# A change to a kernel

A Trainium2 kernel in Tile. Each change is traced through the code before it is run; then its result is given, and at the end why.

## The inputs

From the reference program:

~~~python
D_MODEL = 1024
BATCH = 1
SEQ = 2048
DEPTH = 1
D_PLE = 256
GRID_W = 64
D_NA = D_MODEL // 2
NA_HEADS = 8
NA_HEAD_DIM = D_NA // NA_HEADS
NA_WIN_H = 8
NA_WIN_W = 16
NA_QBLOCK_W = 16
NA_KBLOCK_W = 32
NA_BIAS_H = 2 * NA_WIN_H - 1
NA_BIAS_W = 2 * NA_WIN_W - 1
D_ML = D_MODEL - D_NA
ML_HEADS = 4
ML_HEAD_DIM = D_ML // ML_HEADS
ML_CONV = 5
ML_CHUNK = 128
N_GATES = 4 * ML_HEADS
D_IN = 3 * D_NA + 4 * D_ML + N_GATES
D_MIX = D_NA + D_ML
N_GROUPS = 4
EXPERTS_PER_GROUP = 8
N_EXPERTS = N_GROUPS * EXPERTS_PER_GROUP
TOP_K = 2
D_EXPERT = 512
MOE_BLOCK = 128
EPS = 1e-6
NEG_INF = -1e30
kernel_name = 'hybrid_na2d_mlstm_hmoe_encoder'
_drawn_inputs = setup_inputs
def setup_inputs(seed: int = 0) -> dict:
    key = jax.random.key(seed)
    ks = jax.random.split(key, 26)
    f32 = jnp.float32
    def nrm(k, shape, scale):
        return jax.random.normal(k, shape, f32) * scale
    def gain(k, shape):
        return 1.0 + nrm(k, shape, 0.02)
    f_bias = jnp.linspace(3.0, 6.0, ML_HEADS, dtype=f32)
    b_gate = jnp.concatenate([
        nrm(ks[2], (DEPTH, ML_HEADS), 0.1),
        f_bias + nrm(ks[3], (DEPTH, ML_HEADS), 0.1),
        nrm(ks[4], (DEPTH, ML_HEADS), 0.1),
        f_bias + nrm(ks[5], (DEPTH, ML_HEADS), 0.1)], axis=-1)
    return {
        'x': nrm(ks[0], (BATCH, SEQ, D_MODEL), 1.0),
        'p': nrm(ks[1], (DEPTH, BATCH, SEQ, D_PLE), 1.0),
        'w_in': nrm(ks[6], (DEPTH, D_MODEL, D_IN), D_MODEL ** -0.5),
        'b_gate': b_gate,
        'conv_w': nrm(ks[7], (DEPTH, ML_CONV, 2 * D_ML), ML_CONV ** -0.5),
        'conv_b': nrm(ks[8], (DEPTH, 2 * D_ML), 0.02),
        'rpb': nrm(ks[9], (DEPTH, NA_HEADS, NA_BIAS_H, NA_BIAS_W), 0.1),
        'g_na': gain(ks[10], (DEPTH, D_NA)),
        'g_ml': gain(ks[11], (DEPTH, D_ML)),
        'w_out': nrm(ks[12], (DEPTH, D_MIX, D_MODEL), D_MIX ** -0.5),
        'g_mix': gain(ks[13], (DEPTH, D_MODEL)),
        'g_moe': gain(ks[14], (DEPTH, D_MODEL)),
        'w_route_group': nrm(ks[15], (DEPTH, D_MODEL, N_GROUPS), D_MODEL ** -0.5),
        'b_route_group': nrm(ks[16], (DEPTH, N_GROUPS), 0.01),
        'w_route_expert': nrm(ks[17], (DEPTH, D_MODEL, N_EXPERTS), D_MODEL ** -0.5),
        'b_route_expert': nrm(ks[18], (DEPTH, N_EXPERTS), 0.01),
        'w_exp_gate': nrm(ks[19], (DEPTH, N_EXPERTS, D_MODEL, D_EXPERT), D_MODEL ** -0.5),
        'w_exp_up': nrm(ks[20], (DEPTH, N_EXPERTS, D_MODEL, D_EXPERT), D_MODEL ** -0.5),
        'w_exp_down': nrm(ks[21], (DEPTH, N_EXPERTS, D_EXPERT, D_MODEL), D_EXPERT ** -0.5),
        'g_ple': gain(ks[22], (DEPTH, D_MODEL)),
        'w_ple': nrm(ks[23], (DEPTH, D_PLE, D_MODEL), D_PLE ** -0.5),
        'w_ple_gate': nrm(ks[24], (DEPTH, D_MODEL, D_MODEL), D_MODEL ** -0.5),
        'g_final': gain(ks[25], (D_MODEL,)),
    }
def setup_inputs(seed=0):
    import zlib
    import numpy as np
    out = dict(_drawn_inputs(seed))
    spreads = {}
    factors = {'conv_b': 5.146,
     'g_na': 8.677,
     'g_ml': 16.028,
     'b_route_group': 29.642,
     'b_route_expert': 15.853,
     'g_ple': 64.0,
     'g_final': 7.855,
     'g_moe': 4.965}
    for name, (base, spread) in spreads.items():
        noise = np.random.default_rng([zlib.crc32(name.encode()), seed]).standard_normal(out[name].shape)
        drawn = base * np.exp(spread * noise) if base else spread * noise
        out[name] = jnp.asarray(drawn.astype(out[name].dtype))
    for name, factor in factors.items():
        out[name] = (out[name] * factor).astype(out[name].dtype)
    return out
~~~

## The kernel

This version passes the check below. Parts that the changes do not touch are left out, as marked.

~~~python
import math
from contextlib import ExitStack
import concourse.bass as bass
import concourse.tile as tile
from concourse import mybir
from concourse._compat import with_exitstack
F32 = mybir.dt.float32
R32 = mybir.dt.float32r
BF16 = mybir.dt.bfloat16
I32 = mybir.dt.int32
AF = mybir.ActivationFunctionType
OP = mybir.AluOpType
AX = mybir.AxisListType
PSUM = bass.MemoryType.PSUM
DRAM = bass.MemoryType.DRAM
S = 2048
D = 1024
EPS = 1e-6
NEG = -1e30
CONV = 5
def bcast_rows(ap, n, parts=128, off=0):
    return bass.AP(tensor=ap.tensor, offset=ap.offset + off, ap=[[0, parts], [1, n]])
# ... lines 23 to 29 left out
):
# ... lines 31 to 34 left out
    dpool = ctx.enter_context(tc.tile_pool(name="scratch", bufs=1, space=DRAM))
    cpool = ctx.enter_context(tc.tile_pool(name="consts", bufs=1))
    q_s = dpool.tile([8, 128, S], F32, name="q_s")
    kh_s = dpool.tile([8, 64, S], F32, name="kh_s")
    kl_s = dpool.tile([8, 64, S], F32, name="kl_s")
    v_s = dpool.tile([S, 512], F32, name="v_s")
    qk_s = dpool.tile([1024, S], F32, name="qk_s")
    vm_s = dpool.tile([S, 512], F32, name="vm_s")
    so_s = dpool.tile([S, 512], F32, name="so_s")
    N2, N3 = 10, 3
    NB = 32 + N2 + N3
    NOV = 26
    NT = NB + NOV
    y_s = dpool.tile([2 * S + NT * 128, D], F32, name="y_s")
    ji = cpool.tile([128, 128], I32, name="ji")
    nc.gpsimd.iota(ji, pattern=[[1, 128]], base=0, channel_multiplier=-1)
    ident = cpool.tile([128, 128], F32, name="ident")
    nc.vector.tensor_scalar(ident, ji, 0.0, None, op0=OP.is_equal)
    bg = cpool.tile([128, 16], F32, name="bg")
    nc.sync.dma_start(bg, bcast_rows(b_gate, 16))
    g_i = cpool.tile([128, 2, 4, 16], F32, name="g_i")
    g_f = cpool.tile([128, 2, 4, 16], F32, name="g_f")
    def tok(c):
        return slice(c * 128, c * 128 + 128)
    def rsqrt(pool, ss, n, w):
        v = pool.tile([128, w], F32, name="rs_v")
        nc.vector.tensor_scalar(v, ss, -0.5 / n, -0.5 * EPS, op0=OP.mult, op1=OP.add)
        ri = pool.tile([128, w], I32, name="rs_i")
        nc.vector.tensor_scalar(ri, v.bitcast(I32), 0x7fffffff, 1, op0=OP.bitwise_and, op1=OP.logical_shift_right)
        nc.vector.tensor_scalar(ri, ri, -1, 0x5f3759df - (1 << 22), op0=OP.mult, op1=OP.add)
        r = pool.tile([128, w], F32, name="rs_r")
        t = pool.tile([128, w], F32, name="rs_t")
# ... lines 67 to 76 left out
    def rms_scale(pool, src, n, sq):
        ss = pool.tile([128, 1], F32, name="ss")
        nc.scalar.activation(sq, src, AF.Square, accum_out=ss)
        return rsqrt(pool, ss, n, 1)
    def split(hi, lo, src, sc=1.0):
        nc.scalar.activation(hi, src, AF.Copy, scale=sc)
        if sc == 1.0:
            nc.vector.tensor_tensor(lo, src, hi.bitcast(F32), op=OP.subtract)
        else:
            nc.vector.scalar_tensor_tensor(lo, src, sc, hi.bitcast(F32), op0=OP.mult, op1=OP.subtract)
    def sb(stack, name, bufs, side=None):
        return stack.enter_context(tc.tile_pool(name=name, bufs=bufs, side=side, reuse_waits="tile"))
    def psb(stack, name, bufs, side=None):
        return stack.enter_context(tc.tile_pool(name=name, bufs=bufs, space=PSUM, side=side, reuse_waits="tile"))
    RW = 1088
    rp_s = dpool.tile([8, 128, RW], F32, name="rp_s")
    yn_s = dpool.tile([S, 512], F32, name="yn_s")
    nm_s = dpool.tile([128, 128], F32, name="nm_s")
    wi_s = dpool.tile([128, 128], F32, name="wi_s")
    kn_s = dpool.tile([S, 512], F32, name="kn_s")
    cb_s = dpool.tile([16, 128, 516], F32, name="cb_s")
    h_s = dpool.tile([S, D], F32, name="h_s")
    t_s = dpool.tile([S, D], F32, name="t_s")
    ple_s = dpool.tile([S, D], F32, name="ple_s")
    KC0 = (0, 8, 24, 32)
    CT = (0, 1, 1, 2)
    RB = ((0, 0, 12, 0), (8, 4, 16, -4), (16, 12, 16, -4), (24, 20, 12, -4))
    u_c = cpool.tile([128, 8, 16], F32, name="u_c")
    ws_c = cpool.tile([128, 8, 16], F32, name="ws_c")
    gd_c = cpool.tile([128, 8, 16], F32, name="gd_c")
    dcb = cpool.tile([128, 8, 16], F32, name="dcb")
    logit = cpool.tile([128, 16, 36], F32, name="logit")
    rev = cpool.tile([128, 128], F32, name="rev")
    ones = cpool.tile([128, 128], F32, name="ones")
    def gate_prep(gp, gps):
        j2 = gp.tile([128, 128], I32, name="j2", tag="g_b")
# ... lines 113 to 115 left out
        def T(nm, tag=None):
            return gp.tile([128, 128], F32, name=nm, tag=tag or nm)
        def P(shape):
            return gps.tile(shape, F32, name="gps", tag="mm")
        def local(src, nm):
            ps = P([128, 128])
            v = src.rearrange("p d h c -> p (d h c)")
            nc.tensor.matmul(ps[0:64], v[:, 0:64], ident, start=True, stop=True)
            nc.tensor.matmul(ps[64:128], v[:, 64:128], rev, start=True, stop=True)
            t = T(nm)
            nc.vector.tensor_copy(t, ps)
            return t
# ... lines 128 to 132 left out
        nc.scalar.activation(e, e, AF.Exp, scale=-1.0)
# ... lines 134 to 150 left out
        cm = gp.tile([128, 1], F32, name="g_cm")
# ... lines 152 to 158 left out
        row = gp.tile([1, 2, 8, 16], F32, name="g_row")
        nc.vector.tensor_copy(row.rearrange("p a b c -> p a (b c)"), pr)
        mrow = gp.tile([1, 8, 17], F32, name="g_mr")
# ... lines 162 to 164 left out
        mp_ = gp.tile([1, 8, 16], F32, name="g_mp")
# ... lines 166 to 170 left out
        mc = gp.tile([128, 1], F32, name="g_mc")
        nc.vector.tensor_copy(mc, pc)
        M = T("g_M", "g_e")
# ... lines 174 to 182 left out
        nc.scalar.activation(gd, gd, AF.Exp, scale=-1.0)
# ... lines 184 to 190 left out
        def turned(src):
            ps = P([128, 128])
            nc.tensor.transpose(ps, src, ident)
            t = gp.tile([128, 128], F32, name="g_t", bufs=2)
            nc.vector.tensor_copy(t, ps)
            return t
# ... lines 197 to 211 left out
    def na_phase(wk, psc):
        v_r = v_s.rearrange("(r c) d -> r c d", c=64)
        qhs, kls = [], []
        for i in range(2):
            qhs.append(wk.tile([128, 512], R32, name=f"qh{i}", bufs=1))
            kls.append(wk.tile([128, 1280], R32, name=f"kl{i}", bufs=1))
            nc.gpsimd.dma_start(qhs[i][64:128, :], na_hot[i])
        gna = wk.tile([128, 512], F32, name="gna", bufs=1)
# ... lines 220 to 223 left out
        def prep(u):
# ... lines 225 to 229 left out
            if h % 4 == 0 and j == 0:
                vL = []
                for rg in range(5):
                    r_ = K0 + 4 * rg
                    vL.append([])
                    for cb in range(4):
                        t = wk.tile([128, 256], F32, name="vL", tag="vL", bufs=22)
# ... lines 237 to 240 left out
            if h % 4 == 0:
                cur["o"] = dict(cur["o"])
                cur["o"][j] = wk.tile([128, 4, 256], F32, name="o_all", bufs=3)
            if j == 0:
                kd = wk.tile([128, 1280], R32, name="kd")
# ... lines 246 to 251 left out
                bt = wk.tile([128, 528], F32, name="bt")
# ... lines 253 to 256 left out
            qt = wk.tile([128, 512], R32, name="qt")
# ... lines 258 to 260 left out
            mn = wk.tile([128, 4], F32, name="mn", bufs=3)
            sm = wk.tile([128, 4], F32, name="sm", bufs=3)
            return cur["k"] + (cur["v"], cur["o"][j], qt, qh, mn, sm)
        def score(u, cb, t):
# ... lines 265 to 271 left out
            sc = psc.tile([128, 512], F32, name="sc")
# ... lines 273 to 276 left out
            pt = wk.tile([128, 512], F32, name="pt", tag="pt", bufs=3)
# ... lines 278 to 283 left out
        def turn_p(u, cb, pt):
            pr, hg, h, j = units[u]
            nch = RB[pr * 2 + j][2] // 4
            tp = psc.tile([128, 4, 128], F32, name="tp")
            for c in range(nch):
                nc.tensor.transpose(tp[:, c, :], pt[:, c * 128:(c + 1) * 128], ident)
            pT = wk.tile([128, 4, 128], F32, name="pT")
            if cb % 2:
                nc.vector.tensor_copy(pT[:, :nch, :], tp[:, :nch, :])
            else:
                nc.scalar.activation(pT[:, :nch, :], tp[:, :nch, :], AF.Copy)
            return pT
        def weigh_v(u, cb, pT, t, po):
# ... lines 297 to 305 left out
            if cb == 3:
                rs = wk.tile([128, 4, 1], F32, name="rs")
# ... lines 308 to 311 left out
        def steps():
            T = {0: prep(0)}
            P, Q, O = {}, {}, {}
            n = len(units) * 4
            for i in range(n + 2):
# ... lines 317 to 325 left out
                if 2 <= i:
                    u, cb = divmod(i - 2, 4)
                    if cb == 0:
                        O[u] = psc.tile([128, 4, 64], F32, name="po", bufs=1)
# ... lines 330 to 332 left out
        def finish(o_all, r0, hg):
            ss = wk.tile([128, 4, 4], F32, name="ss_o")
            for cp in range(2):
                sq = wk.tile([128, 8, 64], F32, name="sq_o", tag="pt", bufs=3)
# ... lines 337 to 350 left out
    FILL = 8 * 512
    def drain(g):
        for _ in g:
            pass
    def pull(g, n=1):
        for _ in range(n):
            if next(g, self_) is self_:
                return False
        return True
    self_ = object()
    wo = ExitStack()
    na = ExitStack()
    with ExitStack() as ph:
        apool = sb(ph, "a_act", 2)
        epool = sb(ph, "a_ev", 2)
        pmm = psb(ph, "a_mm", 3)
        gml = epool.tile([128, 512], F32, name="gml", bufs=1)
        cw = epool.tile([128, CONV, 8], F32, name="cw", bufs=1)
        cb_ = epool.tile([128, 8], F32, name="cb_", bufs=1)
        tail = epool.tile([128, 8, 4], F32, name="tail", bufs=1)
        wpools = []
        def load_w(c0, w, sc=1.0):
            wpool = wpools[-1]
            pieces = []
            for k0 in range(0, 8, 2):
                raw = wpool.tile([128, 2, w], F32, name="w_raw", tag="w_raw", bufs=3)
                nc.sync.dma_start(raw, w_in[k0 * 128:(k0 + 2) * 128, c0:c0 + w].rearrange("(k p) c -> p k c", p=128))
                hi = wpool.tile([128, 2, w], R32, name="w_hi", tag="w_hi")
                lo = wpool.tile([128, 2, w], R32, name="w_lo", tag="w_lo")
                split(hi, lo, raw, sc)
                pieces.append((hi, lo))
            return pieces
        aT = {}
        def norm_block(xpool, ptp, b):
            hi = apool.tile([128, 8, 512], R32, name="a_hi", tag="a_hi")
            lo = apool.tile([128, 8, 512], R32, name="a_lo", tag="a_lo")
            aT[b] = (hi, lo)
            for t in range(4):
                r0 = b * 512 + t * 128
                xt = xpool.tile([128, D], F32, name="xt")
                nc.sync.dma_start(xt, x[r0:r0 + 128, :])
                xn = xpool.tile([128, D], F32, name="xn")
                r = rms_scale(xpool, xt, D, xn)
                nc.vector.scalar_tensor_tensor(xn, xt, r, gm, op0=OP.mult, op1=OP.mult)
                for k0 in (0, 4):
                    tp = ptp.tile([128, 4, 128], F32, name="tp")
# ... lines 397 to 399 left out
        def group(ps, pairs):
            n = len(pairs)
            cols, c = 0, ps.shape[1]
            for i, (l_, r_) in enumerate(pairs):
                nc.tensor.matmul(ps, l_, r_, start=(i == 0), stop=(i == n - 1))
                cols += c
                if cols >= FILL and i < n - 1:
                    cols = 0
                    yield
        def col_group(W, ct, b):
            hi, lo = aT[b]
            ps = pmm.tile([128, 512], F32, name="mm")
            sl = slice(ct * 128, ct * 128 + 128)
            pairs = []
            for k in range(8):
                wh, wl = (w_[:, k % 2, sl] for w_ in W[k // 2])
                pairs += [(wh, hi[:, k, :]), (wh, lo[:, k, :]), (wl, hi[:, k, :])]
            yield from group(ps, pairs)
            return ps
        def row_group(W, w, b, t):
            hi, lo = aT[b]
            ps = pmm.tile([128, 512], F32, name="mm")
            sl = slice(t * 128, t * 128 + 128)
            pairs = []
            for k in range(8):
                wh, wl = (w_[:, k % 2, :w] for w_ in W[k // 2])
                pairs += [(hi[:, k, sl], wh), (hi[:, k, sl], wl), (lo[:, k, sl], wh)]
            yield from group(ps[:, :w], pairs)
            return ps
        def do_qk(W, u, b, pool, is_k):
            for ct in range(2):
                h0 = u * 4 + ct * 2
                ps = yield from col_group(W, ct, b)
                eh = pool.tile([128, 512], R32, name="eh")
                el = pool.tile([128, 512], R32, name="el")
# ... lines 435 to 447 left out
        def do_v(W, u, b):
            for t in range(4):
                ps = yield from row_group(W, 256, b, t)
                ev = epool.tile([128, 512], F32, name="ev")
                nc.scalar.activation(ev[:, :256], ps[:, :256], AF.Copy)
                r0 = b * 512 + t * 128
                nc.scalar.dma_start(v_s[r0:r0 + 128, u * 256:u * 256 + 256], ev[:, :256])
                yield
        def do_vog(W, u, b):
            c0 = u * 260
            for t in range(4):
                ps = yield from row_group(W, 260, b, t)
                ev = epool.tile([128, 512], F32, name="ev")
# ... lines 461 to 479 left out
        def do_mqk(W, u, b):
            for ct in range(2):
                c = u * 2 + ct
                z = epool.tile([128, 520], F32, name="z")
# ... lines 484 to 496 left out
                acc = epool.tile([128, 520], F32, name="acc")
# ... lines 498 to 509 left out
        with ExitStack() as p0:
# ... lines 511 to 513 left out
            gm = xpool.tile([128, D], F32, name="gm", bufs=1)
            nc.sync.dma_start(gm, bcast_rows(g_mix, D))
            def unit(kind, u):
                if kind == "q":
                    return load_w(u * 256, 256, 0.125), lambda W, b: do_qk(W, u, b, xpool, False)
                if kind == "k":
                    return load_w(512 + u * 256, 256), lambda W, b: do_qk(W, u, b, xpool, True)
                if kind == "v":
                    return load_w(1024 + u * 256, 256), lambda W, b: do_v(W, u, b)
                if kind == "g":
                    return load_w(2560 + u * 260, 260), lambda W, b: do_vog(W, u, b)
                return load_w(1536 + u * 256, 256), lambda W, b: do_mqk(W, u, b)
            def run(units, blocks):
                us = [unit(*u) for u in units]
                for b in blocks:
                    for W, f in us:
                        drain(f(W, b))
            def late(units, blocks):
                us = [unit(*units[0])]
                for i in range(len(units)):
                    if i + 1 < len(units):
                        us.append(unit(*units[i + 1]))
                    W, f = us[i]
                    for b in blocks:
                        yield from f(W, b)
# ... lines 539 to 547 left out
            rt = xpool.tile([8, 26, 32], F32, name="xt")
# ... lines 549 to 567 left out
        nas = na_phase(sb(na, "n_w", 2, "right"), psb(na, "n_sc", 2, "right"))
        with tc.manual_schedule(engines={mybir.EngineType.PE}):
            fill = late([("g", 3), ("g", 0), ("g", 1), ("g", 2)] + [("m", u) for u in (2, 3, 0, 1)], (2, 3))
            gate = gate_prep(gw, pmm)
            n = 0
            while pull(fill):
                pull(nas)
                if n >= 20:
                    pull(gate)
                n += 1
            drain(gate)
    if stop <= 2:
        return
    with ExitStack() as ph:
        lc = sb(ph, "l_c", 1)
        lw = sb(ph, "l_w", 2)
        pqk = psb(ph, "l_qk", 1)
        pst = psb(ph, "l_st", 2)
        mk = []
        for d, op in ((0, OP.is_lt), (1, OP.is_gt)):
            m = lc.tile([128, 1, 128], F32, name=f"mk{d}")
            nc.vector.tensor_scalar(m[:, 0, :], ji, 0.0, NEG, op0=op, op1=OP.mult)
            mk.append(m.to_broadcast([128, 4, 128]))
        gmo = lc.tile([128, D], F32, name="gmo")
        nc.sync.dma_start(gmo, bcast_rows(g_moe, D))
        wr = lc.tile([128, 8, 36], F32, name="wr")
# ... lines 594 to 596 left out
        def load_vm(c):
            v1 = lw.tile([128, 4, 129], F32, name="v1")
            nc.sync.dma_start(v1[:, :, 0:128], vm_s[tok(c), :].rearrange("p (h e) -> p h e", h=4))
            nc.vector.memset(v1[:, :, 128:129], 1.0)
            return v1
        def weigh(d, cc, v1):
            vw = lw.tile([128, 4, 129], F32, name="vw")
            wv = ws_c[:, d * 4:d * 4 + 4, cc:cc + 1]
            nc.gpsimd.tensor_tensor(vw, v1, wv.to_broadcast([128, 4, 129]), op=OP.mult)
            return vw
        def new_state(d, cc, C, Cn, kn, vw, hps=(0, 1)):
            for hp in hps:
                st = pst.tile([128, 2, 129], F32, name="st")
                for j in range(2):
                    h = hp * 2 + j
                    nc.tensor.matmul(st[:, j, :], kn[:, h, :], vw[:, h, :], start=True, stop=True)
                for j in range(2):
                    h = hp * 2 + j
                    nc.vector.scalar_tensor_tensor(Cn[:, h, :], C[:, h, :], dcb[:, d * 4 + h, cc:cc + 1], st[:, j, :],
                                                   op0=OP.mult, op1=OP.add)
        def state():
            return lw.tile([128, 4, 129], F32, name="Cn", tag="C", bufs=3)
        def zero_state():
            C = state()
            nc.vector.memset(C, 0.0)
            return C
        def back_load(c):
            kT = lw.tile([128, 4, 128], F32, name="kT")
            nc.sync.dma_start(kT, qv[:, 4:8, tok(c)])
            return kT, load_vm(c)
        def back_turn(c, kT):
            ps = pqk.tile([128, 4, 128], F32, name="qk")
            for h in range(4):
                nc.tensor.transpose(ps[:, h, :], kT[:, h, :], ident)
            kn = lw.tile([128, 4, 128], F32, name="kn")
            nc.scalar.activation(kn, ps, AF.Copy)
            nc.scalar.dma_start(kn_s[tok(c), :], kn.rearrange("p h e -> p (h e)"))
            return kn
        with tc.manual_schedule(engines={mybir.EngineType.PE}):
            C = zero_state()
            ld = {15: back_load(15)}
            kn = back_turn(15, ld[15][0])
            for c in range(15, -1, -1):
                pull(nas)
                nc.gpsimd.dma_start(cb_s[c], C.rearrange("p h e -> p (h e)"))
                if c:
                    ld[c - 1] = back_load(c - 1)
                    vw = weigh(1, 15 - c, ld[c][1])
                    kn2 = back_turn(c - 1, ld[c - 1][0])
                    pull(nas)
                    Cn = state()
                    new_state(1, 15 - c, C, Cn, kn, vw)
                    C, kn = Cn, kn2
            drain(nas)
        na.close()
        wopool = sb(wo, "wo", 2, "right")
        his, los = [], []
        for k in range(8):
            raw = lw.tile([128, D], F32, name="wo_raw", bufs=3)
            nc.sync.dma_start(raw, w_out[0, k * 128:(k + 1) * 128, :])
            hi = wopool.tile([128, D], R32, name="wo_hi", bufs=8)
            lo = wopool.tile([128, D], R32, name="wo_lo", bufs=8)
            split(hi, lo, raw)
            his.append(hi)
            los.append(lo)
        pnd = psb(ph, "l_nd", 2)
        pmm = psb(ph, "l_mm", 3)
        def scores(c):
            qT = lw.tile([128, 4, 128], F32, name="qT")
            nc.sync.dma_start(qT, qv[:, 0:4, tok(c)])
            kT = lw.tile([128, 4, 128], F32, name="kT")
            nc.sync.dma_start(kT, qv[:, 4:8, tok(c)])
            qk = pqk.tile([128, 4, 128], F32, name="qk")
            for h in range(4):
                nc.tensor.matmul(qk[:, h, :], kT[:, h, :], qT[:, h, :], start=True, stop=True)
            out_ = []
            for d in range(2):
                cc = c if d == 0 else 15 - c
                bc = lw.tile([128, 4, 128], F32, name="bc")
                nc.sync.dma_start(bc, bass.AP(tensor=nm_s.tensor, offset=nm_s.offset + (d * 64 + cc) * 128,
                                              ap=[[0, 128], [2048, 4], [1, 128]]))
                qw = lw.tile([128, 4, 128], F32, name="qw", bufs=4)
                nc.sync.dma_start(qw, bass.AP(tensor=wi_s.tensor, offset=wi_s.offset + (d * 64 + cc) * 128,
                                              ap=[[0, 128], [2048, 4], [1, 128]]))
                nc.gpsimd.tensor_tensor(bc, bc, mk[d], op=OP.add)
                nc.gpsimd.tensor_tensor(qw, qw, qT, op=OP.mult)
                E = lw.tile([128, 4, 128], F32, name="E", bufs=4)
                for h in range(4):
                    nc.scalar.activation(E[:, h, :], bc[:, h, :], AF.Exp, bias=u_c[:, d * 4 + h, cc:cc + 1])
                nc.vector.tensor_tensor(E, qk, E, op=OP.mult)
                out_.append((E, qw))
            v1 = load_vm(c)
            Cb = lw.tile([128, 4, 129], F32, name="Cb")
            nc.sync.dma_start(Cb, cb_s[c].rearrange("p (h e) -> p h e", h=4))
            kn = lw.tile([128, 4, 128], F32, name="kn")
            nc.sync.dma_start(kn, kn_s[tok(c), :].rearrange("p (h e) -> p h e", h=4))
            so = lw.tile([128, 4, 128], F32, name="so")
            nc.sync.dma_start(so, so_s[tok(c), :].rearrange("p (h e) -> p h e", h=4))
            return out_, v1, Cb, kn, so
        def mix(c, d, hf, Eq, v1, Cd):
            cc = c if d == 0 else 15 - c
            E, qw = Eq
            dn = lw.tile([128, 4], F32, name="dn")
            for hp_ in range(2):
                nd = pnd.tile([128, 2, 129], F32, name="nd", tag="nd")
                for j in range(2):
                    h = hp_ * 2 + j
                    nc.tensor.matmul(nd[:, j, :], E[:, h, :], v1[:, h, :], start=True, stop=False)
                    nc.tensor.matmul(nd[:, j, :], qw[:, h, :], Cd[:, h, :], start=False, stop=True)
                dv = dn[:, hp_ * 2:hp_ * 2 + 2]
                gv = gd_c[:, d * 4 + hp_ * 2:d * 4 + hp_ * 2 + 2, cc]
                nc.vector.scalar_tensor_tensor(dv, nd[:, :, 128], -1.0, gv, op0=OP.mult, op1=OP.max)
                nc.vector.tensor_tensor(dv, nd[:, :, 128], dv, op=OP.max)
                nc.vector.reciprocal(dv, dv)
                for j in range(2):
                    h = hp_ * 2 + j
                    src = nd[:, j, 0:128]
                    if d == 0:
                        nc.scalar.activation(hf[:, h, :], src, AF.Copy, scale=dn[:, h:h + 1])
                    else:
                        nc.vector.scalar_tensor_tensor(hf[:, h, :], src, dn[:, h:h + 1], hf[:, h, :],
                                                       op0=OP.mult, op1=OP.add)
        def head_norm(hf, so):
            ss = lw.tile([128, 4], F32, name="ss_m")
            sq = lw.tile([128, 128], F32, name="sq_m", bufs=1)
            for h in range(4):
                nc.scalar.activation(sq, hf[:, h, :], AF.Square, accum_out=ss[:, h:h + 1])
            r = rsqrt(lw, ss, 128, 4)
            for h in range(4):
                nc.vector.scalar_tensor_tensor(hf[:, h, :], hf[:, h, :], r[:, h:h + 1], so[:, h, :],
                                               op0=OP.mult, op1=OP.mult)
        def turn(c, hf):
            yn = lw.tile([128, 512], F32, name="yn")
            nc.sync.dma_start(yn, yn_s[tok(c), :])
            yh = lw.tile([128, 8, 128], R32, name="yh")
            yl = lw.tile([128, 8, 128], R32, name="yl")
            for k0 in (0, 4):
                ty = pmm.tile([128, 4, 128], F32, name="mm")
                for j in range(4):
                    src = yn[:, j * 128:j * 128 + 128] if k0 == 0 else hf[:, j, :]
                    nc.tensor.transpose(ty[:, j, :], src, ident)
                split(yh[:, k0:k0 + 4, :], yl[:, k0:k0 + 4, :], ty)
            return yh, yl
        def project(c2, yh, yl, hx):
            ps = pmm.tile([128, 512], F32, name="mm")
            cs = slice(c2 * 512, c2 * 512 + 512)
            m = 0
            for k in range(8):
                for a_, w_ in ((yh, his[k]), (yh, los[k]), (yl, his[k])):
                    nc.tensor.matmul(ps, a_[:, k, :], w_[:, cs], start=(m == 0), stop=(m == 23))
                    m += 1
            nc.vector.tensor_tensor(hx[:, cs], ps, hx[:, cs], op=OP.add)
        def norm_t(c, hx):
            nc.gpsimd.dma_start(h_s[tok(c), :], hx)
            tn = lw.tile([128, D], F32, name="tn")
            r = rms_scale(lw, hx, D, tn)
            nc.vector.scalar_tensor_tensor(tn, hx, r, gmo, op0=OP.mult, op1=OP.mult)
            nc.gpsimd.dma_start(t_s[tok(c), :], tn)
            return tn
        def turn_t(tn):
            tT = lw.tile([128, 8, 128], F32, name="tT", bufs=1)
            for k0 in (0, 4):
                tp = pmm.tile([128, 4, 128], F32, name="mm")
                for k in range(4):
                    nc.tensor.transpose(tp[:, k, :], tn[:, (k0 + k) * 128:(k0 + k + 1) * 128], ident)
                nc.scalar.activation(tT[:, k0:k0 + 4, :], tp, AF.Copy)
            return tT
        def route(c, tT):
            lg = pmm.tile([128, 36], F32, name="mm")
            for k in range(8):
                nc.tensor.matmul(lg, tT[:, k, :], wr[:, k, :], start=(k == 0), stop=(k == 7))
            nc.vector.tensor_copy(logit[:, c, :], lg)
        C = zero_state()
        s0, s1, s2, s3 = {}, {}, {}, {}
        with tc.manual_schedule(engines={mybir.EngineType.PE}):
            for i in range(20):
                c1, c2, c3, c4 = i - 1, i - 2, i - 3, i - 4
                if 0 <= c1 < 16:
                    Eqs, v1, Cb, kn, so = s0.pop(c1)
                    hf = lw.tile([128, 4, 128], F32, name="hf")
                    if c1 < 15:
                        vw = weigh(0, c1, v1)
                        Cn = state()
                        new_state(0, c1, C, Cn, kn, vw, (0,))
                    mix(c1, 0, hf, Eqs[0], v1, C)
                    if c1 < 15:
                        new_state(0, c1, C, Cn, kn, vw, (1,))
                        C = Cn
                    mix(c1, 1, hf, Eqs[1], v1, Cb)
                    head_norm(hf, so)
                    s1[c1] = hf
                if 0 <= c2 < 16:
                    s2[c2] = turn(c2, s1.pop(c2))
                if 0 <= c3 < 16:
                    yh, yl = s2.pop(c3)
                    hx = lw.tile([128, D], F32, name="hx")
                    nc.sync.dma_start(hx, x[tok(c3), :])
                    project(0, yh, yl, hx)
                if 0 <= c4 < 16:
                    tT = turn_t(s3.pop(c4))
                if i < 16:
                    s0[i] = scores(i)
                if 0 <= c3 < 16:
                    project(1, yh, yl, hx)
                    s3[c3] = norm_t(c3, hx)
                if 0 <= c4 < 16:
                    route(c4, tT)
    wo.close()
    if stop <= 3:
        return
    w1 = cpool.tile([128, 16], F32, name="w1")
    w2 = cpool.tile([128, 16], F32, name="w2")
    idx = cpool.tile([128, NT], I32, name="idx")
    dst = cpool.tile([128, NT], I32, name="dst")
    eid = cpool.tile([1, 32], I32, name="eid")
    oid = cpool.tile([1, NOV], I32, name="oid")
    novr = cpool.tile([1, 1], I32, name="novr")
    with ExitStack() as ph:
        pp = sb(ph, "p_w", 2, "right")
        pps = psb(ph, "p_ps", 2)
        rp = sb(ph, "r_w", 1, "right")
        rps = psb(ph, "r_ps", 1)
        def rt3(nm, n=32):
            return rp.tile([128, 16, n], F32, name=nm)
        def b3(ap, n):
            return ap.rearrange("p (c o) -> p c o", o=1).to_broadcast([128, 16, n])
        def be(ap, n=32):
            return ap.rearrange("p (o e) -> p o e", o=1).to_broadcast([128, 16, n])
        def tt(o, a, b_, op):
            nc.vector.tensor_tensor(o, a, b_, op=op)
        br = rp.tile([128, 36], F32, name="br")
        nc.sync.dma_start(br[:, 0:4], bcast_rows(b_route_group, 4))
        nc.sync.dma_start(br[:, 4:36], bcast_rows(b_route_expert, 32))
        io = rp.tile([128, 128], F32, name="io")
        nc.gpsimd.iota(io, pattern=[[1, 128]], base=0, channel_multiplier=0, allow_small_or_imprecise_dtypes=True)
        vcol = rp.tile([128, 32], F32, name="vcol")
        nc.gpsimd.iota(vcol, pattern=[[128, 32]], base=1, channel_multiplier=1, allow_small_or_imprecise_dtypes=True)
        dump = rp.tile([128, NT], F32, name="dump")
        nc.gpsimd.iota(dump, pattern=[[128, NT]], base=2 * S + 1, channel_multiplier=1,
                       allow_small_or_imprecise_dtypes=True)
        tri = rp.tile([128, 128], BF16, name="tri")
        nc.vector.tensor_scalar(tri, ji, 0.0, None, op0=OP.is_gt)
        oneb = rp.tile([128, 128], BF16, name="oneb")
# ... lines 840 to 844 left out
        def red(nm, src, op):
            o = rp.tile([128, 16], F32, name=nm)
            nc.vector.tensor_reduce(o, src, axis=AX.X, op=op)
            return o
        def first_max(nm, src, n):
            m = red(nm + "m", src, OP.max)
            eq = rt3(nm + "e", n)
            tt(eq, src, b3(m, n), OP.is_lt)
            nc.vector.scalar_tensor_tensor(eq, eq, 1000.0, be(io[:, 0:n], n), op0=OP.mult, op1=OP.add)
            ix = red(nm + "i", eq, OP.min)
            tt(eq, be(io[:, 0:n], n), b3(ix, n), OP.is_equal)
            return m, eq
# ... lines 857 to 868 left out
        oh = rp.tile([128, 16, 32], BF16, name="oh")
# ... lines 870 to 884 left out
        px = rps.tile([128, 16, 32], F32, name="px")
        nc.tensor.matmul(px.rearrange("p c e -> p (c e)"), tri, ohv, start=True, stop=True)
        tb = rps.tile([128, 16, 32], F32, name="tb")
        nc.tensor.matmul(tb.rearrange("p c e -> p (c e)"), oneb, ohv, start=True, stop=True)
        pre = rp.tile([128, 17, 32], F32, name="pre")
# ... lines 890 to 895 left out
        def r1(nm):
            return rp.tile([128, 32], F32, name=nm)
        key = r1("key")
        nc.vector.scalar_tensor_tensor(key, cnt, 32.0, io[:, 0:32], op0=OP.mult, op1=OP.subtract)
        cmpm = rp.tile([128, 32, 32], F32, name="cmpm")
# ... lines 901 to 918 left out
        ovi = rp.tile([128, 32], I32, name="ovi")
# ... lines 920 to 935 left out
        ecol = rp.tile([32, 2], F32, name="ecol")
# ... lines 937 to 939 left out
        def by_rank(col, row, op, hi_, o_):
            pc = rps.tile([32, 32], F32, name="pc")
            nc.tensor.matmul(pc[:, 0:1], row[0:1, :], ones[0:1, 0:1], start=True, stop=True)
            rc = rp.tile([32, 1], F32, name="rc", bufs=2)
            nc.vector.tensor_copy(rc, pc[:, 0:1])
            em = rp.tile([32, 32], F32, name="em", bufs=2)
            nc.vector.tensor_scalar(em, io[0:32, 0:32], rc, None, op0=op)
            pe_ = rps.tile([32, 32], F32, name="pc")
            nc.tensor.matmul(pe_[0:1, :], ecol[:, col:col + 1], em, start=True, stop=True)
            nc.vector.tensor_scalar(o_, pe_[0:1, 0:hi_], 31.0, None, op0=OP.min)
# ... lines 950 to 952 left out
        pix = rps.tile([128, NT], F32, name="pix")
        n = 0
        iom = io[:, 0:NT]
        for kk, o_ in enumerate((oh1, oh2)):
            tt(o_, o_, sl, OP.mult)
            sf = red(f"sf{kk}", o_, OP.add)
            bi = rp.tile([128, 16], I32, name=f"bi{kk}")
            nc.vector.tensor_copy(bi, sf)
            nc.vector.tensor_scalar(bi, bi, 7, None, op0=OP.arith_shift_right)
            bf = rp.tile([128, 16], F32, name=f"bf{kk}")
            nc.vector.tensor_copy(bf, bi)
            of = rp.tile([128, 16], F32, name=f"of{kk}")
            nc.vector.scalar_tensor_tensor(of, bf, -128.0, sf, op0=OP.mult, op1=OP.add)
            for c in range(16):
                oo = rp.tile([128, 128], F32, name="oo", bufs=3)
                nc.gpsimd.tensor_scalar(oo, io, of[:, c:c + 1], None, op0=OP.is_equal)
                ob = rp.tile([128, NT], F32, name="ob", bufs=3)
# ... lines 970 to 973 left out
        ixs = rp.tile([128, NT], F32, name="ixs")
# ... lines 975 to 980 left out
        wpr = pp.tile([128, 2, D], F32, name="wpr", bufs=1)
        nc.sync.dma_start(wpr, w_ple[0].rearrange("(k p) c -> p k c", p=128))
        wph = pp.tile([128, 2, D], R32, name="wph", bufs=1)
        wpl = pp.tile([128, 2, D], R32, name="wpl", bufs=1)
        split(wph, wpl, wpr)
        for c in range(16):
            pt = pp.tile([128, 256], F32, name="pt_p")
            nc.sync.dma_start(pt, p[0, 0, tok(c), :])
            tp = pps.tile([128, 2, 128], F32, name="ptp")
            for k in range(2):
                nc.tensor.transpose(tp[:, k, :], pt[:, k * 128:k * 128 + 128], ident)
            th = pp.tile([128, 2, 128], R32, name="pth")
            tl = pp.tile([128, 2, 128], R32, name="ptl")
            split(th, tl, tp)
            po = pp.tile([128, D], F32, name="po_p")
            for c2 in range(2):
                ps = pps.tile([128, 512], F32, name="pmm")
# ... lines 998 to 1007 left out
    with ExitStack() as ph:
        NPC = 14
        wp = ph.enter_context(tc.tile_pool(name="m_w", reuse_waits="tile", bufs=NPC))
        pgu = ph.enter_context(tc.tile_pool(name="m_gu", reuse_waits="tile", bufs=4, space=PSUM))
        ptr = ph.enter_context(tc.tile_pool(name="m_tr", reuse_waits="tile", bufs=2, space=PSUM))
        py = ph.enter_context(tc.tile_pool(name="m_y", reuse_waits="tile", bufs=2, space=PSUM))
        def piece(src):
            raw = wp.tile([128, D], F32, name="m_raw", tag="m_raw", bufs=4)
            nc.sync.dma_start(raw.rearrange("p (k c) -> p k c", k=src.shape[1]), src)
            hi = wp.tile([128, D], R32, name="m_hi", tag="m_hi")
            lo = wp.tile([128, D], R32, name="m_lo", tag="m_lo")
            split(hi, lo, raw)
            return hi, lo
        def expert(ev):
            out_ = []
            for w_, rows in ((w_exp_gate, 256), (w_exp_up, 256), (w_exp_down, 128)):
                out_.append([piece(w_[0, bass.ds(ev, 1), k * rows:(k + 1) * rows, :]
                                   .rearrange("o (k p) f -> p (o k) f", p=128)) for k in range(4)])
            return out_
        def transposed(pool, src, n, nm, bufs):
            hi = pool.tile([128, n, 128], R32, name=nm + "h", bufs=bufs)
            lo = pool.tile([128, n, 128], R32, name=nm + "l", bufs=bufs)
            for k0 in range(0, n, 4):
                tp = ptr.tile([128, 4, 128], F32, name="tr")
                for k in range(4):
                    nc.tensor.transpose(tp[:, k, :], src[:, (k0 + k) * 128:(k0 + k + 1) * 128], ident)
                split(hi[:, k0:k0 + 4, :], lo[:, k0:k0 + 4, :], tp)
            return hi, lo
        def prod(pairs, pieces, w, c0):
            per = D // w
            n = per * len(pieces)
            for q, (wh, wl) in enumerate(pieces):
                for ps, hi, lo in pairs:
                    for kk in range(per):
                        k = q * per + kk
                        o = kk * w + c0
                        for i, (a_, w_) in enumerate(((hi, wh), (hi, wl), (lo, wh))):
                            nc.tensor.matmul(ps, a_[:, k, :], w_[:, o:o + 512], start=(k == 0 and i == 0),
                                             stop=(k == n - 1 and i == 2))
        with tc.tile_pool(name="m_x", reuse_waits="tile", bufs=2) as mp:
            scat = []
            def blocks(weights, ixs_, dsts, again=False):
                xs = []
                for ix in ixs_:
                    xg = mp.tile([128, D], F32, name="xg", bufs=3)
# ... lines 1053 to 1055 left out
                gps_ = [(pgu.tile([128, 512], F32, name="gu"), xh, xl) for xh, xl in xs]
                prod(gps_, weights[0], 512, 0)
                hss = []
                for ps, _, _ in gps_:
                    hs = mp.tile([128, 512], F32, name="hs", bufs=3)
                    nc.scalar.activation(hs, ps, AF.Silu)
                    hss.append(hs)
                ups_ = [(pgu.tile([128, 512], F32, name="gu"), xh, xl) for xh, xl in xs]
                prod(ups_, weights[1], 512, 0)
                for hs, (ps, _, _), ds_ in zip(hss, ups_, dsts):
                    nc.vector.tensor_tensor(hs, ps, hs, op=OP.mult)
                    hh, hl = transposed(mp, hs, 4, "h", 2)
                    yo = mp.tile([128, D], F32, name="yo")
                    for c2 in range(2):
                        ps_y = py.tile([128, 512], F32, name="py")
# ... lines 1071 to 1079 left out
            with tc.For_i(0, nov) as j:
                oe = mp.tile([1, 1], I32, name="oe")
                nc.vector.tensor_copy(oe, oid[0:1, bass.ds(j, 1)])
                ov_ = nc.sync.value_load(oe[0:1, 0:1], min_val=0, max_val=31)
                ox = mp.tile([128, 1], I32, name="ox")
                nc.vector.tensor_copy(ox, idx[:, bass.ds(j + NB, 1)])
                od = mp.tile([128, 1], I32, name="od")
# ... lines 1087 to 1102 left out
        ep = ph.enter_context(tc.tile_pool(name="e_x", reuse_waits="tile", bufs=2))
        gpl = ep.tile([128, D], F32, name="gpl", bufs=1)
        nc.sync.dma_start(gpl, bcast_rows(g_ple, D))
        gfi = ep.tile([128, D], F32, name="gfi", bufs=1)
        nc.sync.dma_start(gfi, bcast_rows(g_final, D))
        wg = [piece(w_ple_gate[0, k * 128:k * 128 + 128, :].rearrange("(k p) f -> p k f", p=128)) for k in range(8)]
        def ple_in(c):
            h = ep.tile([128, D], F32, name="h2", bufs=3)
            nc.sync.dma_start(h, h_s[tok(c), :])
            pl = ep.tile([128, D], F32, name="pl")
            nc.sync.dma_start(pl, ple_s[tok(c), :])
            for r0, w_ in ((0, w1), (S, w2)):
                yg = ep.tile([128, D], F32, name="yg")
                nc.sync.dma_start(yg, y_s[r0 + c * 128:r0 + c * 128 + 128, :])
                nc.vector.scalar_tensor_tensor(h, yg, w_[:, c:c + 1], h, op0=OP.mult, op1=OP.add)
            n_ = ep.tile([128, D], F32, name="n2")
# ... lines 1119 to 1121 left out
        def ple_out(c, h, pl, nh, nl):
            n_ = ep.tile([128, D], F32, name="n3")
            for c2 in range(2):
                ps = pgu.tile([128, 512], F32, name="gu")
                prod([(ps, nh, nl)], wg, 1024, c2 * 512)
                cs = slice(c2 * 512, c2 * 512 + 512)
                nc.scalar.activation(n_[:, cs], ps, AF.Sigmoid)
            nc.vector.tensor_tensor(n_, n_, pl, op=OP.mult)
            nc.vector.tensor_tensor(h, h, n_, op=OP.add)
            r = rms_scale(ep, h, D, n_)
            nc.vector.scalar_tensor_tensor(n_, h, r, gfi, op0=OP.mult, op1=OP.mult)
            nc.gpsimd.dma_start(out[tok(c), :], n_)
# ... lines 1134 to 1139 left out
_INS = ['x', 'p', 'w_in', 'b_gate', 'conv_w', 'conv_b', 'rpb', 'g_na', 'g_ml', 'w_out', 'g_mix', 'g_moe',
# ... lines 1141 to 1161 left out
def host_arrays(inputs):
    import numpy as np
    arrays = {n: np.ascontiguousarray(inputs[n]) for n in _INS}
    arrays['na_hot'], arrays['na_bad'] = _na_consts()
    return arrays
def kernel(**inputs):
# ... lines 1168 to 1171 left out
    for name, a in host_arrays(inputs).items():
        arrays[f"in_{name}_dram"] = a
        args.append(nc.dram_tensor(f"in_{name}_dram", a.shape, mybir.dt.from_np(a.dtype), kind="ExternalInput").ap())
    args.append(nc.dram_tensor("out_0_dram", (1, S, D), F32, kind="ExternalOutput").ap())
# ... lines 1176 to 1180 left out
~~~

## The check

Each version is built for the chip and then run in the instruction-level simulator with its race detector on. The run must end, and the outputs must be finite and agree with the reference within bounds. A version can fail by a data race, a semaphore race, a deadlock, NaN or inf, wrong values, a read of memory that it has not written, or a refusal by the build. The simulator fills memory that was never written with NaN and refuses most reads of bytes that still belong to an earlier tile. Tile gives a tile its slot at its first write; tiles of one tag take their slots in the order in which the code first writes them, while other ready work may be reordered; a deadlock over slots is found when the kernel is built. The race detector takes semaphore waits and drains, with what follows from them, as order. Queue order serves between TensorE's matmuls and transposes, except in the row-tile case below; on another engine it does not order a compute instruction's write after an earlier compute instruction's read, whatever the distance. It also counts as data races, when nothing orders them, two engines on one PSUM bank and 32-partition quadrant, reads included; two matmuls from different row tiles of one tiling mode into one bank and quadrant; and two Pool instructions in which different Q7 cores both read or both write the same 16 partitions, the cores being counted from each operand's start partition. A wait on an engine's compute instruction covers its earlier compute instructions. Most reads of SBUF or PSUM bytes last written under another tensor's name are refused, padding included.

## Change 1, to the kernel above

~~~diff
--- before.py
+++ after.py
@@ -599,8 +599,12 @@
             nc.sync.dma_start(v1[:, :, 0:128], vm_s[tok(c), :].rearrange("p (h e) -> p h e", h=4))
             nc.vector.memset(v1[:, :, 128:129], 1.0)
             return v1
-        def weigh(d, cc, v1):
+        def weigh(d, cc, v1, act=False):
             vw = lw.tile([128, 4, 129], F32, name="vw")
+            if act:
+                for h in range(4):
+                    nc.scalar.activation(vw[:, h, :], v1[:, h, :], AF.Copy, scale=ws_c[:, d * 4 + h, cc:cc + 1])
+                return vw
             wv = ws_c[:, d * 4:d * 4 + 4, cc:cc + 1]
             nc.gpsimd.tensor_tensor(vw, v1, wv.to_broadcast([128, 4, 129]), op=OP.mult)
             return vw
@@ -632,35 +636,6 @@
             nc.scalar.activation(kn, ps, AF.Copy)
             nc.scalar.dma_start(kn_s[tok(c), :], kn.rearrange("p h e -> p (h e)"))
             return kn
-        with tc.manual_schedule(engines={mybir.EngineType.PE}):
-            C = zero_state()
-            ld = {15: back_load(15)}
-            kn = back_turn(15, ld[15][0])
-            for c in range(15, -1, -1):
-                pull(nas)
-                nc.gpsimd.dma_start(cb_s[c], C.rearrange("p h e -> p (h e)"))
-                if c:
-                    ld[c - 1] = back_load(c - 1)
-                    vw = weigh(1, 15 - c, ld[c][1])
-                    kn2 = back_turn(c - 1, ld[c - 1][0])
-                    pull(nas)
-                    Cn = state()
-                    new_state(1, 15 - c, C, Cn, kn, vw)
-                    C, kn = Cn, kn2
-            drain(nas)
-        na.close()
-        wopool = sb(wo, "wo", 2, "right")
-        his, los = [], []
-        for k in range(8):
-            raw = lw.tile([128, D], F32, name="wo_raw", bufs=3)
-            nc.sync.dma_start(raw, w_out[0, k * 128:(k + 1) * 128, :])
-            hi = wopool.tile([128, D], R32, name="wo_hi", bufs=8)
-            lo = wopool.tile([128, D], R32, name="wo_lo", bufs=8)
-            split(hi, lo, raw)
-            his.append(hi)
-            los.append(lo)
-        pnd = psb(ph, "l_nd", 2)
-        pmm = psb(ph, "l_mm", 3)
         def scores(c):
             qT = lw.tile([128, 4, 128], F32, name="qT")
             nc.sync.dma_start(qT, qv[:, 0:4, tok(c)])
@@ -693,6 +668,38 @@
             so = lw.tile([128, 4, 128], F32, name="so")
             nc.sync.dma_start(so, so_s[tok(c), :].rearrange("p (h e) -> p h e", h=4))
             return out_, v1, Cb, kn, so
+        with tc.manual_schedule(engines={mybir.EngineType.PE}):
+            s0, s1, s2, s3 = {}, {}, {}, {}
+            C = zero_state()
+            ld = {15: back_load(15)}
+            kn = back_turn(15, ld[15][0])
+            for c in range(15, -1, -1):
+                pull(nas)
+                nc.gpsimd.dma_start(cb_s[c], C.rearrange("p h e -> p (h e)"))
+                if c:
+                    ld[c - 1] = back_load(c - 1)
+                    vw = weigh(1, 15 - c, ld[c][1], True)
+                    kn2 = back_turn(c - 1, ld[c - 1][0])
+                    pull(nas)
+                    Cn = state()
+                    new_state(1, 15 - c, C, Cn, kn, vw)
+                    C, kn = Cn, kn2
+                if c == 2:
+                    s0[0] = scores(0)
+            drain(nas)
+        na.close()
+        wopool = sb(wo, "wo", 2, "right")
+        his, los = [], []
+        for k in range(8):
+            raw = lw.tile([128, D], F32, name="wo_raw", bufs=3)
+            nc.sync.dma_start(raw, w_out[0, k * 128:(k + 1) * 128, :])
+            hi = wopool.tile([128, D], R32, name="wo_hi", bufs=8)
+            lo = wopool.tile([128, D], R32, name="wo_lo", bufs=8)
+            split(hi, lo, raw)
+            his.append(hi)
+            los.append(lo)
+        pnd = psb(ph, "l_nd", 2)
+        pmm = psb(ph, "l_mm", 3)
         def mix(c, d, hf, Eq, v1, Cd):
             cc = c if d == 0 else 15 - c
             E, qw = Eq
@@ -767,9 +774,8 @@
                 nc.tensor.matmul(lg, tT[:, k, :], wr[:, k, :], start=(k == 0), stop=(k == 7))
             nc.vector.tensor_copy(logit[:, c, :], lg)
         C = zero_state()
-        s0, s1, s2, s3 = {}, {}, {}, {}
         with tc.manual_schedule(engines={mybir.EngineType.PE}):
-            for i in range(20):
+            for i in range(1, 20):
                 c1, c2, c3, c4 = i - 1, i - 2, i - 3, i - 4
                 if 0 <= c1 < 16:
                     Eqs, v1, Cb, kn, so = s0.pop(c1)
~~~

### Trace

**Step 1. The hunks in order.**
- `weigh` gains `act=False`. With `act` it writes `vw[:, h, :]` by four ScalarE Copy activations, scaled by `ws_c[:, d*4+h, cc:cc+1]`. Tags touched: `vw`, `v1`.
- The backward block is removed from its place above `scores`, with the `wopool`, `pnd` and `pmm` set-up.
- The same block returns below `scores`, with `s0..s3` made first, `weigh(..., True)`, and `if c == 2: s0[0] = scores(0)` at the end of a trip. This touches `qT`, `kT`, `qk`, `bc`, `qw`, `E`, `v1`, `Cb`, `kn`, `so`, and the DRAM tiles `nm_s`, `wi_s`, `vm_s`, `so_s`, `qk_s` (through `qv`), `cb_s[0]` and `kn_s[tok(0)]`.
- The second `s0, s1, s2, s3 = ...` goes, and the forward loop becomes `range(1, 20)`.

**Step 2. Is the ScalarE form of `weigh` legal and complete?**
Each activation reads `v1[:, h, :]`, [128,129] F32 in SBUF, with a [128,1] scale operand. The Trainium skill's ScalarE page lists a per-partition pointer as a legal scale. Heads 0..3 cover all 4x129 columns of `vw`. The column index `d*4+h` with d=1 gives 4..7, the same columns as the slice `ws_c[:, d * 4:d * 4 + 4, cc:cc + 1]`. For c=15, cc=0; for c=1, cc=14, inside 16. The values match the Pool product. The count column 128 comes from the memset to 1.0, and all of `v1` is written in `load_vm`. This closes.

**Step 3. Do the names exist at their new places?**
`scores` needs `pqk`, `lw`, `mk`, `u_c`, `qv` and `load_vm`. The backward code already uses `qv` in `back_load`, and the others stand above the moved block. `scores` does not use `pmm` or `pnd`, which are opened after `na.close()`. `project` reads `his` and `los` only when called later. All names resolve.

**Step 4. Does the forward loop still receive every chunk?**
Before, i=0 did only `s0[0] = scores(0)`, since c1..c4 were negative. Now i=1 has c1=0 and pops `s0[0]`, then makes `s0[1]`. A middle trip, i=8, pops 7 and makes 8. At i=15 `scores(15)` runs, at i=16 it is popped, and i=19 ends with `route(15)`. `s0` is not reset after the backward loop, because the second initialisation was removed. The indices close.

**Step 5. Can holding chunk 0's tiles from c=2 block the two-slot tags?**
Tag `kn`: at c=2, `kn_2` is read by `new_state`, and `kn_1` came from `back_turn(1)`. `scores(0)` takes the slot of `kn_2` and holds it. At c=1, `back_turn(0)` wants a slot. Its transposes write PSUM and need none; its ScalarE copy needs the slot of `kn_1`, which is released by the matmuls of `new_state(1, 14, ...)`. Those need `vw`, `C` and `kn_1`, and not `kn_0`. There is no cycle.

Tag `v1`: at c=2 the chunk 2 tile is released by `weigh`, and `scores(0)` takes that slot. At c=1 `back_load(0)` needs the chunk 1 slot, which frees after `weigh(1, 14, ld[1][1], True)`. That activation waits for the chunk 1 load, issued a trip earlier. No cycle results if ScalarE and the loads are reordered as the slots free.

Tag `kT`: `kT_1` ends at `back_turn(1)`, and the scores tile ends at its four matmuls, so both slots come free.

**Step 6. Does the one-buffer PSUM tag `qk` cycle?**
`back_turn(1)` fills it and the ScalarE copy frees it. `scores(0)` fills it on TensorE, and VectorE's `tensor_tensor(E, qk, E)` frees it. That instruction needs `E` from `bc`, `nm_s` and `u_c`. `drain(gate)` traces the gate work before this phase, although the writing lines inside `gate_prep` are left out. Next `back_turn(0)` takes the bank. `E` and `qw` have four buffers and only two are taken. No wait points back at the transposes of chunk 0.

**Step 7. Who writes `kn_s[tok(0), :]` before `scores(0)` loads it?**
The load is `nc.sync.dma_start(kn, kn_s[tok(c), :]...)` with c=0, rows 0..127. The only printed writer is in `back_turn(c)`: `nc.scalar.dma_start(kn_s[tok(c), :], ...)`. The calls run `back_turn(15)` before the loop, then `back_turn(c - 1)`: c=15 writes chunk 14, c=3 writes chunk 2, and c=2 writes chunk 1. Then `if c == 2` runs `scores(0)`. Chunk 0 is written only at c=1, one trip later. The rows are still unwritten. Dependencies follow the traced order, so this pair becomes read first and write after; no wait can make the load see the later store.

**Step 8. Who writes `cb_s[0]`?**
The load is `nc.sync.dma_start(Cb, cb_s[c]...)` with c=0. The store `nc.gpsimd.dma_start(cb_s[c], ...)` stands at the head of each trip. Up to c=2 it has written indices 15 down to 2. Index 0 is written at c=0, two trips after the load. All 128x516 values of `cb_s[0]` are therefore unwritten when read. The state itself does not exist yet either: it needs `new_state` at c=2 and at c=1. `cb_s` and `kn_s` are each one DRAM tile, already written in part by earlier stores, so the build sees a tile that has been partly written.

**Step 9. What of the other loads in `scores(0)`?**
`vm_s`, `so_s` and `qk_s` belong to the projection phase, which ends with `while pull(fill)` before this phase. Their stores for chunk 0 are in left-out lines. `nm_s` and `wi_s` come from the gate work. None of them depends on a later trip of the backward loop, unlike steps 7 and 8.

**Step 10. Consequence of steps 7 and 8.**
The unwritten bytes hold the NaN fill. `mix(0, 1, ..., Cb)` would put them through `matmul(nd, qw, Cd)`, and `new_state(0, 0, C, Cn, kn, ...)` would put `kn` into every later state. The loads themselves are met earlier than those products. The later stores to chunk 0 do not refresh `Cb` or `kn` in SBUF, because `scores(0)` is never called again.

**Step 11. Weighing.**
The ScalarE product, the loop bounds, the names and the slots close. Two faults are certain on every schedule: `scores(0)` at c=2 reads `kn_s` rows 0..127, written at c=1, and `cb_s[0]`, written at c=0. Both are reads of scratch memory that nothing has written yet. The forecast is a failure as a read of never-written memory; NaN appearing in the mLSTM products is the second way the same fault could be reported.

Verdict before the run: it reads memory that it has not written, or goes out of bounds (chance of passing: 2 in 100).

### Result

The version produced NaN or inf.

~~~text
NonfiniteError: cb_s_81 has 66048 nan elements, 100%
~~~

## Trying a fix

Step 8 found it: the message's `cb_s_81` is `cb_s`, and 66048 is the 128 x 516 of `cb_s[0]`, wholly unwritten. Step 7's `kn_s` rows are the same slip. `scores(0)` must follow both stores; the trip `c == 0` is the first that does.

~~~diff
--- before.py
+++ after.py
@@ -685,5 +685,5 @@
                     new_state(1, 15 - c, C, Cn, kn, vw)
                     C, kn = Cn, kn2
-                if c == 2:
+                if c == 0:
                     s0[0] = scores(0)
             drain(nas)
~~~

At `c == 0` the store to `cb_s[0]` opens the trip and `back_turn(0)` has stored its `kn_s` rows a trip earlier, so both loads follow written bytes. `scores(0)` still runs before `drain(nas)`, and ScalarE still weighs. No later `back_turn` or `back_load` competes for `kn`, `v1`, `kT` or `qk`. Buffer counts stay. The remaining risk is slots or space held beside the attention tail, which the build already accepted at `c == 2`. Chance of passing: 88 in 100.

The patched version passed the check.

The run confirms that both loads in `scores(0)` now follow their stores, though the patched version was not run on a chip. It is a cure: the call stands after both stores in the code, and no check is loosened. It gives up the early start: the scores matmuls of chunk 0 now come after the last `new_state` of the backward loop, still before `drain(nas)`. Only the `Cb` and `kn` loads needed the later place.

## Why change 1 failed

The rule that decides is Tile's: dependencies follow the traced order, so a load traced before its store orders the store behind the load and never waits for the data. In the kernel before the change, the whole backward loop was traced ahead of the first `scores(0)`, and that order alone protected both scratch tiles.

A chip would be harmed too: by the code's order the loads take whatever the scratch held before, and chunk 0's backward term and the forward states come out wrong. This is not run on a chip.

The trace in hindsight. Steps 7 and 8 decided it and hold: each finds a load traced ahead of its only printed store.

Step 11 ranks the two forms of report wrongly. It forecasts a read of never-written memory and puts the NaN second, "in the mLSTM products"; the result was a NaN finding, in the scratch slice itself. The fault it names is the real one.

The `kn_s` fault of step 7 is real, but the message does not name it; the patched version removes it as well. The patched version keeps the ScalarE `weigh` and `range(1, 20)`, which supports steps 2 and 4 in the simulator. Steps 5 and 6 argue about slots and the `qk` bank for the place at `c == 2`, and the patched version, with the call at `c == 0`, does not test them there. The run of change 1 supports them: it got past the build, where a deadlock over slots is found. Step 9 rests on left-out lines; the pass agrees with it.

To carry over. When a helper that loads from DRAM scratch is hoisted into the loop that fills that scratch, list each load's index and find the trip that stores it. A store traced in a later trip cannot feed the load.
